# A change to a kernel

A Trainium2 kernel in Tile. Each change is traced through the code before it is run; then its result is given, and at the end why.

## The inputs

From the reference program:

~~~python
D_MODEL = 1024
BATCH = 1
SEQ = 512
DEPTH = 1
GRID_W = 64
NA_HEADS = 8
NA_HEAD_DIM = 64
NA_WIN_H_MAX = 8
NA_WIN_W = 16
NA_WIDTH = NA_HEADS * NA_HEAD_DIM
MLA_HEADS = 8
MLA_Q_RANK = 384
MLA_KV_RANK = 256
MLA_NOPE_DIM = 64
MLA_ROPE_DIM = 32
MLA_V_DIM = 64
MLA_WIDTH = MLA_HEADS * MLA_V_DIM
ROPE_BASE = 10000.0
Q_BLOCK = 128
MIX_WIDTH = NA_WIDTH + MLA_WIDTH
IN_PROJ_WIDTH = 3 * NA_WIDTH + MLA_Q_RANK + MLA_KV_RANK + MLA_ROPE_DIM
PEER_HEADS = 8
PEER_N_KEYS = 128
PEER_N_EXPERTS = PEER_N_KEYS * PEER_N_KEYS
PEER_KEY_DIM = 256
PEER_TOPK = 16
PEER_CHUNK = 128
PLE_DIM = 256
DN_ALPHA = float((2 * DEPTH) ** 0.25)
DN_BETA = float((8 * DEPTH) ** -0.25)
LN_EPS = 1e-5
kernel_name = "hybrid_na_mla_peer_deepnorm_block"
_drawn_inputs = setup_inputs
def setup_inputs(seed: int = 0) -> dict:
    key = jax.random.key(seed)
    ks = jax.random.split(key, 24)
    f32 = jnp.float32
    nrm = lambda k, shape, sc: jax.random.normal(k, shape, f32) * sc
    D = D_MODEL
    qd = MLA_NOPE_DIM + MLA_ROPE_DIM
    return {
        "x": nrm(ks[0], (BATCH, SEQ, D), 1.0),
        "p": nrm(ks[1], (DEPTH, BATCH, SEQ, PLE_DIM), 1.0),
        "emb_ln_g": 1.0 + nrm(ks[2], (D,), 0.02),
        "emb_ln_b": nrm(ks[3], (D,), 0.02),
        "w_in": nrm(ks[4], (DEPTH, D, IN_PROJ_WIDTH), D ** -0.5),
        "mla_q_norm_g": 1.0 + nrm(ks[5], (DEPTH, MLA_Q_RANK), 0.02),
        "mla_kv_norm_g": 1.0 + nrm(ks[6], (DEPTH, MLA_KV_RANK), 0.02),
        "w_uq": nrm(ks[7], (DEPTH, MLA_Q_RANK, MLA_HEADS * qd), MLA_Q_RANK ** -0.5),
        "w_ukv": nrm(ks[8], (DEPTH, MLA_KV_RANK, MLA_HEADS * (MLA_NOPE_DIM + MLA_V_DIM)), MLA_KV_RANK ** -0.5),
        "na_rpb": nrm(ks[9], (DEPTH, NA_HEADS, 2 * NA_WIN_H_MAX - 1, 2 * NA_WIN_W - 1), 0.5),
        "w_o": nrm(ks[10], (DEPTH, MIX_WIDTH, D), MIX_WIDTH ** -0.5 * DN_BETA),
        "ln1_g": 1.0 + nrm(ks[11], (DEPTH, D), 0.02),
        "ln1_b": nrm(ks[12], (DEPTH, D), 0.02),
        "peer_w_q": nrm(ks[13], (DEPTH, D, PEER_HEADS * PEER_KEY_DIM), D ** -0.5),
        "peer_sub_keys": nrm(ks[14], (DEPTH, 2, PEER_N_KEYS, PEER_KEY_DIM // 2), (PEER_KEY_DIM // 2) ** -0.5),
        "peer_u": nrm(ks[15], (DEPTH, PEER_N_EXPERTS, D), D ** -0.5),
        "peer_v": nrm(ks[16], (DEPTH, PEER_N_EXPERTS, D), DN_BETA * PEER_HEADS ** -0.5),
        "ple_w": nrm(ks[17], (DEPTH, PLE_DIM, D), PLE_DIM ** -0.5 * DN_BETA),
        "ple_gate_w": nrm(ks[18], (DEPTH, D, D), D ** -0.5),
        "ple_gate_b": nrm(ks[19], (DEPTH, D), 0.02),
        "ln2_g": 1.0 + nrm(ks[20], (DEPTH, D), 0.02),
        "ln2_b": nrm(ks[21], (DEPTH, D), 0.02),
    }
def setup_inputs(seed=0):
    import zlib
    import numpy as np
    out = dict(_drawn_inputs(seed))
    spreads = {}
    factors = {'mla_q_norm_g': 8.0,
     'mla_kv_norm_g': 8.0,
     'ple_gate_b': 28.182,
     'ln2_g': 8.746,
     'ln2_b': 8.128,
     'na_rpb': 4.672}
    for name, (base, spread) in spreads.items():
        noise = np.random.default_rng([zlib.crc32(name.encode()), seed]).standard_normal(out[name].shape)
        drawn = base * np.exp(spread * noise) if base else spread * noise
        out[name] = __import__('jax').numpy.asarray(drawn.astype(out[name].dtype))
    for name, factor in factors.items():
        out[name] = (out[name] * factor).astype(out[name].dtype)
    return out
~~~

## The kernel

This version passes the check below. Parts that the changes do not touch are left out, as marked.

~~~python
import math
from contextlib import ExitStack
import concourse.bass as bass
import concourse.tile as tile
from concourse import mybir
from concourse._compat import with_exitstack
from concourse.masks import make_identity
F32 = mybir.dt.float32
F32R = mybir.dt.float32r
I32 = mybir.dt.int32
F16 = mybir.dt.float16
U32 = mybir.dt.uint32
AF = mybir.ActivationFunctionType
OP = mybir.AluOpType
AX = mybir.AxisListType
PSUM = bass.MemoryType.PSUM
D = 1024
T = 512
GRID_W = 64
ROWS = 8
HEADS = 8
NK = 128
TOPK = 16
ALPHA = float(2.0 ** 0.25)
EPS = 1e-5
QD = 96
N_G = 128
N_D = T - N_G
# ... lines 29 to 34 stand in the diff
KEPT = 12
KEPT_K = 8
FIRST = 40
PACE = 1.1
AHEAD = 14.0
LAG = 6.0
BESIDE = 26
PRE = BESIDE
OWN = 1.2
OWN_G = 0.7
OWN_G_LATE = 4.0
SEAM = 7.0
WAIT = 8.4
OWN_LATE = 10.0
LATE = 0.57
OT = 8
OV = 5
W_SCALE = 32768.0
G_SPLIT = 1.0
OI_ACT = 2
SPLIT_OH, SPLIT_OJ = 1.0, 0.65
NEG = -1e30
NA_KEYS = 256
NA_FROM = (0, 64, 192, 256)
GATS = 8
NO_GATHER = 1
GE_AHEAD = 3
GES = 8
RAWS = 4
EARLY = 15
LAST_IN = {"gt1": 44, "bs0": 22, "bs1": 27}
LOW = -3.0e38
FEED_NA = 3.1
FEED_LAT = 1.1
GAP_SMALL, GAP_EDGE, GAP_SUMS, GAP_ROUTE = 96, 216, 128, 40
ROW_N = [TOPK // (a + 1) for a in range(TOPK)]
ROW_ST = [sum(ROW_N[:a]) for a in range(TOPK)]
N_CAND = sum(ROW_N)
@with_exitstack
def tile_encoder_layer(ctx: ExitStack, tc: tile.TileContext, A: dict, out: bass.AP):
    nc = tc.nc
    fixed = ctx.enter_context(tc.tile_pool(name="fixed", bufs=1))
    small = ctx.enter_context(tc.tile_pool(name="small", bufs=4))
    small.tile([128, GAP_SMALL], F32, name="gap", bufs=1)
    keep = ctx.enter_context(tc.tile_pool(name="keep", bufs=1))
    psH = ctx.enter_context(tc.tile_pool(name="psH", bufs=2, space=PSUM))
    wst = ctx.enter_context(tc.tile_pool(name="wst", bufs=2))
    dram = ctx.enter_context(tc.tile_pool(name="dram", bufs=1, space=bass.MemoryType.DRAM))
# ... lines 83 to 86 left out
    ple_dram = dram.tile([4, 128, D], F32, name="ple_dram")
# ... lines 88 to 92 left out
    def split(hi, lo, src, scale=None):
        if scale is None:
            cut = nc.scalar.copy(hi, src), nc.vector.tensor_tensor(lo, src, r32(hi), op=OP.subtract)
            for ins, prev in zip(cut, turned):
                tc.add_manual_dep(ins.ins, prev.ins.name, mybir.DependencyInfo(mybir.DependencyClass.NoSync,
                                                                               mybir.DependencyReason.DATA),
                                  reason="order")
            return cut
        else:
            nc.scalar.mul(hi, src, scale)
            nc.vector.scalar_tensor_tensor(lo, src, scale, r32(hi), op0=OP.mult, op1=OP.subtract)
    def stream(src, shape, scale=None):
        raw = wst.tile([128] + shape, F32, name="raw", bufs=3)
        nc.sync.dma_start(raw, src)
        hi = wst.tile([128] + shape, F32R, name="whi")
        lo = wst.tile([128] + shape, F32R, name="wlo")
        cut = split(hi, lo, raw, scale)
        return (hi, lo, cut[0]) if cut else (hi, lo)
# ... lines 111 to 119 left out
    def layer_norm(r, g, b, sums=None, scr=None):
# ... lines 121 to 130 left out
        else:
            neg = mu[:, 1:2]
            nc.vector.tensor_tensor(neg, sums[:, 0:1], sums[:, 1:2], op=OP.add)
            nc.vector.tensor_scalar(neg, neg, -1.0 / D, None, op0=OP.mult)
            sq = wst.tile([128, D], F32, name="raw", bufs=3) if scr is None else scr
            nc.scalar.activation(sq, r, AF.Square, bias=neg, accum_out=ss)
            nc.vector.tensor_scalar(ve, ss, 1.0 / D, EPS, op0=OP.mult, op1=OP.add)
# ... lines 138 to 145 left out
    def row_bcast(pool, src, name, bufs=1):
        t = pool.tile([128, D], F32, name=name, bufs=bufs)
        nc.sync.dma_start(t, bass.AP(tensor=src.tensor, offset=src.offset, ap=[[0, 128], [1, D]]))
        return t
    h = [keep.tile([128, D], F32, name=f"h_{c}") for c in range(4)]
    hTh = keep.tile([128, 2, 8, T // 2], F32R, name="hTh")
    hTl = keep.tile([128, 2, 8, T // 2], F32R, name="hTl")
# ... lines 153 to 156 left out
    def flat_of(t, i, n=1):
        return t.rearrange("p a b c -> p (a b c)")[:, i * T:(i + n) * T]
# ... lines 159 to 176 left out
    def transpose_to(dst_h, dst_l, src, c):
        for g in range(2):
# ... lines 179 to 184 left out
            cut = split(chunk_of(dst_h, ks, c), chunk_of(dst_l, ks, c), v)
        return cut
# ... lines 187 to 201 left out
    def run_heads(kinds, feeds, at_unit):
# ... lines 203 to 205 left out
        def step():
            while feeds:
                if next(feeds[0][1], feeds) is not feeds:
                    return True
                feeds.pop(0)
            return False
        for i in range(-2, len(ids) + 1):
            if i + 2 < len(ids):
                u = ids[i + 2]
                while feeds and feeds[0][0] <= 4 * u[0] + u[1] and step():
# ... lines 216 to 218 left out
            while fed >= 1:
                step()
                fed -= 1
            if 0 <= i < len(ids):
                kd, m, b, hh = ids[i]
                if kd:
                    pts[ids[i]] = transposed([probs.pop(ids[i])], kinds[kd][2])
                elif hh:
                    pts[kd, m, b] = transposed([probs.pop((kd, m, b, x)) for x in range(2)], kinds[kd][2])
            if i >= 2 and i % 2 == 0:
                kd, m, b, _ = ids[i - 1]
                if kd:
                    kinds[kd][1](m, b, [pts.pop((kd, m, b, hh)) for hh in range(2)])
                elif b % 2:
                    kinds[kd][1](m, b, [pts.pop((kd, m, x)) for x in (b - 1, b)])
            if i in at_unit:
                at_unit[i]()
        while step():
# ... lines 237 to 243 left out
    with tc.tile_pool(name="ln0", bufs=1, reuse_waits="tile") as ln0, \
# ... lines 245 to 247 left out
        def value_weight(kk):
            raw = wst.tile([128, 2, 512], F32, name="raw", bufs=3) if kk < 3 else ln0.tile([128, 2, 512], F32,
                                                                                         name="vraw3")
            nc.sync.dma_start(raw, A["w_in"][kk * 256:(kk + 1) * 256, 1024:1536].rearrange("(k p) n -> p k n", p=128))
            vraw.append(raw)
        vraw = []
        rows_in(0)
        wide = {n: ln0.tile([128, D], F32, name=n) for n in ("eg", "eb")}
        eg_row = ln0.tile([1, D], F32, name="egr")
        src = A["emb_ln_g"]
        nc.scalar.dma_start(eg_row, bass.AP(tensor=src.tensor, offset=src.offset, ap=[[0, 1], [1, D]]))
# ... lines 259 to 263 left out
        nc.sync.dma_start(wide["eb"], bass.AP(tensor=src.tensor, offset=src.offset, ap=[[0, 128], [1, D]]))
# ... lines 265 to 300 left out
        def norm_end(c):
            mu, ys = stats.pop(c)
# ... lines 303 to 306 left out
        def turn(c):
            out = []
            for g in range(2):
# ... lines 310 to 314 left out
                out.append((chunk_of(hTh, ks, c), chunk_of(hTl, ks, c), ps.rearrange("p (a b) -> p a b", b=128)))
            return out
        vps = {}
        def values(c, terms, ks, first=False, last=False):
            if c not in vps:
                vps[c] = ps_tile("pj")
            for k in ks:
                for x in terms:
                    nc.tensor.matmul(vps[c], chunk_of(hTl if x == "l" else hTh, k, c), (aTl if x == "w" else aTh)[:, k],
# ... lines 324 to 344 left out
        parts = turn(0)
        ple = ple_first(1)
        norm_begin(1)
        for x in parts:
            split(*x)
# ... lines 350 to 362 left out
        parts = turn(1)
        norm_begin(2)
        for x in parts:
            split(*x)
# ... lines 367 to 371 left out
        parts = turn(2)
        norm_begin(3)
        for x in parts:
            split(*x)
# ... lines 376 to 380 left out
        parts = turn(3)
        values(2, "l", range(8), last=True)
        for x in parts:
            split(*x)
# ... lines 385 to 395 left out
    def proj_steps(ps, w, m=128):
        for k in range(8):
            mm3(ps.rearrange("p (a b) -> p a b", a=2), (w[0][:, k, :m], w[1][:, k, :m]),
                (whole_of(hTh, k), whole_of(hTl, k)), k == 0, k == 7)
# ... lines 400 to 412 left out
    srcs.append(part_src(A["w_uv"], 0, 512, 2))
    for m in range(4):
        if m % 2 == 0:
            srcs.append(part_src(A["w_qr"], m // 2 * 256, 256, 3))
        srcs += [part_src(A["w_qn"], m * 128, 128, 3), part_src(A["w_uk"], m * 128, 128, 2)]
    ready = []
    def next_weight():
        w = ready.pop() if ready else stream(*srcs.pop(0))
        if srcs:
            ready.append(stream(*srcs.pop(0)))
        return w
    def latent_k(i, lat):
# ... lines 425 to 432 left out
        lat.append((cg, sq))
# ... lines 434 to 447 left out
    def latent_k_norm(lat):
# ... lines 449 to 455 left out
        for i, (cg, _) in enumerate(lat):
            nc.vector.tensor_tensor(cg, cg, bc, op=OP.mult)
            split(ckh[:, i, :], ckl[:, i, :], cg)
        yield
    sq_q = ip.tile([128, T], F32, name="sq_q", bufs=1)
    def latent_q(i):
# ... lines 462 to 464 left out
        split(cqh[:, i], cql[:, i], ps, gq[:, i:i + 1])
# ... lines 466 to 479 left out
    def rope_key():
# ... lines 481 to 488 left out
        split(krh, krl, kt)
# ... lines 490 to 495 left out
    def na_proj(m):
# ... lines 497 to 500 left out
        for hh in range(2):
            rows = slice(64 * hh, 64 * hh + 64)
            split(qh[rows, hh], ql[rows, hh], ps[rows], 0.125)
# ... lines 504 to 508 left out
        split(kh, kl, ps)
# ... lines 510 to 525 left out
    def na_product(m, b, pts):
# ... lines 527 to 536 left out
        if b == 3:
            split(aTh[:, m, :], aTl[:, m, :], na_pv.pop(m))
    kpar, qpar = {}, {}
    def latent_values():
        for par in range(2):
            for b in range(2):
                for j, store in ((0, kpar), (1, qpar)):
                    i = par * 4 + b * 2 + j
                    store[par, b] = (flat_of(hTh, i), flat_of(hTl, i))
# ... lines 546 to 567 left out
    def rope_q(r):
        w = next_weight()
        px, py = ps_tile("pj"), ps_tile("pj")
# ... lines 571 to 574 left out
        nc.vector.tensor_tensor(py, py, sinT, op=OP.mult)
        nc.vector.tensor_tensor(t1, t1, py, op=OP.add)
        split(qrh[r], qrl[r], t1)
# ... lines 578 to 581 left out
    def mla_proj(m):
# ... lines 583 to 595 left out
        for par in range(2):
# ... lines 597 to 602 left out
            for st, ps in ((qpar, psq), (kpar, psk)):
                split(st[par, b][0][rows], st[par, b][1][rows], ps[rows])
# ... lines 605 to 620 left out
    def mla_product(m, c, pts):
# ... lines 622 to 628 left out
        if c == 3:
            split(aTh[:, 4 + m, :], aTl[:, 4 + m, :], mla_pv.pop(m))
    def load_w2():
        for kk in range(4):
            raw = wst.tile([128, 2, 512], F32, name="raw", bufs=3)
            nc.sync.dma_start(raw, A["w_o"][kk * 256:(kk + 1) * 256, 512:1024].rearrange("(k p) n -> p k n", p=128))
            split(late_tiles["w2h"][:, 2 * kk:2 * kk + 2], late_tiles["w2l"][:, 2 * kk:2 * kk + 2], raw)
# ... lines 636 to 675 left out
    praw = wst.tile([128, 2, T], F32, name="raw", bufs=3)
    nc.sync.dma_start(praw, A["pT"].rearrange("(k p) t -> p k t", p=128))
    split(pTh, pTl, praw)
    ple_w = stream(A["ple_w"][:, 512:1024].rearrange("(k p) n -> p k n", p=128), [2, 512], scale=0.5)
    for c in range(4):
# ... lines 681 to 687 left out
        end_of_norm = transpose_to(hTh, hTl, h[c], c)
# ... lines 689 to 698 left out
    NGC, NDC = N_G // 128, N_D // 128
    NTG = N_D // GT
    u_rows, v_rows = A["u_rows"], A["v_rows"]
    ge_dram = dram.tile([SPILL, 128, N_U], F32, name="ge_dram")
    g_dram = dram.tile([NTG, 128, 128 * GT], F32, name="g_dram")
    pB = ctx.enter_context(tc.tile_pool(name="pB", bufs=1, reuse_waits="tile"))
    base = [pB.tile([128, D], F32, name=f"base_{c}") if c < NGC else h[c] for c in range(4)]
# ... lines 706 to 710 left out
    def expert_in(i):
# ... lines 712 to 714 left out
        for k in range(8):
            mm3(ps[:, :N_U], (u[0][:, k], u[1][:, k]), (hTh[:, 1, k, :], hTl[:, 1, k, :]), k == 0, k == 7)
# ... lines 717 to 723 left out
    pK = ctx.enter_context(tc.tile_pool(name="pK", bufs=1, reuse_waits="tile"))
# ... lines 725 to 750 left out
    h_s = rw.tile([128, D], F32, name="h_s")
    gb = rw.tile([128, D], F32, name="gb")
    for k in range(8):
        nc.gpsimd.tensor_tensor(whole[:, k, :], r32(hTh[:, 1, k, :]), r32(hTl[:, 1, k, :]), op=OP.add)
# ... lines 755 to 773 left out
    bs = [ctx.enter_context(tc.tile_pool(name="bs0", bufs=1, side="right", reuse_waits="tile")), bs1]
# ... lines 775 to 794 left out
    for g in range(16):
        if g == 6:
            tc.keep_in_program_order(nc.sync.dma_start(gb, bass.AP(
                tensor=A["gate_b"].tensor, offset=A["gate_b"].offset, ap=[[0, 128], [1, D]])))
            nc.sync.dma_start(h_s, h[NGC])
        if g == 1:
            turned.extend(end_of_norm)
# ... lines 802 to 808 left out
        if g < 2:
            first.append((w, ps))
            if g == 0:
                continue
            for lo in range(2):
                for w, ps in first:
                    for k in range(8):
                        mm3(ps[:, lo * 256:lo * 256 + 256], (w[0][:, k], w[1][:, k]),
                            (hTh[:, lo, k, :], hTl[:, lo, k, :]), k == 0, k == 7)
# ... lines 818 to 820 left out
        for k in range(8):
            mm3(ps.rearrange("p (a b) -> p a b", a=2), (w[0][:, k], w[1][:, k]), (whole_of(hTh, k), whole_of(hTl, k)),
# ... lines 823 to 825 left out
    rg = pR.enter_context(tc.tile_pool(name="rg", bufs=1, reuse_waits="tile"))
    rs = pR.enter_context(tc.tile_pool(name="rs", bufs=1, reuse_waits="tile"))
    def route(c, res):
# ... lines 829 to 835 left out
        while a < 16:
# ... lines 837 to 858 left out
        nc.vector.tensor_tensor(d1[:, 1:16], ix[:, 0, 1:16], ix[:, 0, 0:15], op=OP.subtract)
        wide = [128, 16, 16, 8]
        def by_row(x):
            return x.unsqueeze(2).to_broadcast(wide)
        def by_pick(x):
            return x.unsqueeze(1).to_broadcast(wide)
        def row_sum(m, x, out):
            p = bt.tile(wide, F16, name="oh_j")
            nc.vector.tensor_tensor(p, m, by_row(x), op=OP.mult)
            n = 8
            while n > 1:
                nc.vector.tensor_tensor(p[:, 0:n], p[:, 0:n], p[:, n:2 * n], op=OP.add)
                n //= 2
            nc.vector.tensor_tensor(out, p[:, 0], p[:, 1], op=OP.add)
        gone(3)
        m = bt.tile(wide, F16, name="oh_i")
        nc.vector.tensor_tensor(m, by_pick(at_c), by_row(start_c), op=OP.is_ge)
        yield 2.4
        e1 = rt.tile([128, 128], F32, name="e1" + own)
        gone(4)
        row_sum(m, d1, e1.rearrange("p (h k) -> p k h", k=16))
        yield 2.4
        nc.scalar.activation(gw, gw, AF.Exp)
        first_c = rt.tile([128, 16, 8], F16, name="first_c")
        gone(5)
        row_sum(m, dst_c, first_c)
        yield 2.4
        nc.vector.tensor_tensor(at_c, at_c, first_c, op=OP.subtract)
        gone(6)
        m = bt.tile(wide, F16, name="oh_i")
        nc.vector.tensor_tensor(m, by_pick(at_c), by_row(count_c), op=OP.is_equal)
        gs = rt.tile([128, 16], F32, name="gs")[:, 0:8]
        nc.vector.reduce_sum(gs, g3, axis=AX.X)
        nc.vector.reciprocal(gs, gs)
        nc.vector.tensor_tensor(g3, g3, gs.unsqueeze(2).to_broadcast([128, 8, 16]), op=OP.mult)
        yield 2.0
        e2 = rt.tile([128, 128], F32, name="e2" + own)
        row_sum(m, ix[:, 1], e2.rearrange("p (h k) -> p k h", k=16))
        if c < NGC:
            nc.vector.scalar_tensor_tensor(i_sel[:, c, :], e1, 128.0, e2, op0=OP.mult, op1=OP.add)
        res.extend((e1, e2, gw))
        yield 2.5
# ... lines 901 to 906 stand in the diff
        while due > 0:
            done = next(pe_work, 1e9)
            due -= done
        if due < -1e6:
            due = 0.0
    def build_g_split(c, e1, e2, gw):
        nonlocal due, nst
        ps = ps_tile("tr")
        for i, x in enumerate((e1, e2, gw)):
            nc.tensor.transpose(ps[:, i * 128:(i + 1) * 128], x, ident)
        due -= 0.35
        yield None
        e32 = bt.tile([128, 3, 128], F32, name="eT", bufs=1)
        ne = e32[:, 2]
        eT = e32[:, 0:2].rearrange("p a b -> p (a b)").bitcast(F16).rearrange("p (x g s t) -> p x g s t", x=2, s=2, t=OT)
        keys, wt = eT[:, 0], eT[:, 1]
        pairs = bt.tile([128, 128, 2], F16, name="ne", bufs=1)
        nc.vector.tensor_copy(keys.rearrange("p g s t -> p s g t"),
                              ps[:, 0:256].rearrange("p (s g t) -> p s g t", s=2, t=OT))
        w = ps[:, 256:384].rearrange("p (g t) -> p g t", t=OT)
        nc.scalar.mul(wt[:, :, 0], w, W_SCALE)
        nc.scalar.mul(ne, ps[:, 0:128], -1.0)
        nc.vector.tensor_copy(pairs, iota.unsqueeze(2).to_broadcast([128, 128, 2]))
        nc.vector.scalar_tensor_tensor(wt[:, :, 1], w, W_SCALE, wt[:, :, 0], op0=OP.mult, op1=OP.subtract)
        yield 1.2
        np_ = OT // 2
        def products(q, oh, oj):
            out = []
            for r in range(OT // 4):
                ps = ps_tile("tr")
                for i in range(4):
                    a, b = divmod(4 * r + i, 2)
                    for part in range(2):
                        nc.tensor.matmul(ps[:, i * 128:(i + 1) * 128], oj[:, part, a, :, b], oh[:, a, :, b],
                                         start=(part == 0), stop=(part == 1))
                out.append(ps)
            return out
        def leave(q, sums):
            nonlocal stage, nst
            if q * OT % GT == 0:
                gone(f"bs{nst % 2}")
                stage = bs[nst % 2].tile([128, 128, GT], F32, name="g_st")
                nst += 1
            for r, ps in enumerate(sums):
                x = OT * q % GT + 4 * r
                nc.scalar.mul(stage[:, :, x:x + 4], ps.rearrange("p (t i) -> p i t", t=4), 1.0 / W_SCALE)
            if (q + 1) * OT % GT == 0:
                g = (c - NGC) * (128 // GT) + q * OT // GT
# ... lines 955 to 961 stand in the diff
        for q in range(128 // OT):
            oh = bt.tile(wide, F16, name="oh_i")
            by_v = [128, 2 * np_ - OI_ACT, 128, 2]
            nc.vector.tensor_tensor(oh[:, OI_ACT:], pairs.unsqueeze(1).to_broadcast(by_v),
                                    keys[:, q].rearrange("p s (a b) -> p (s a) b", b=2)[:, OI_ACT:].unsqueeze(2)
                                    .to_broadcast(by_v), op=OP.is_equal)
            for i in range(2 * OI_ACT):
                nc.scalar.activation(oh[:, i // 2, :, i % 2], iota, AF.Abs, bias=ne[:, OT * q + i:OT * q + i + 1])
            nc.scalar.activation(oh[:, 0:OI_ACT], oh[:, 0:OI_ACT], AF.Relu, bias=1.0, scale=-1.0)
            if ahead:
                sums = products(*ahead)
                due -= G_SPLIT
            yield SPLIT_OH
            oj = bt.tile([128, 2, np_, 128, 2], F16, name="oh_j")
            for part in range(2):
                nc.vector.tensor_tensor(oj[:, part], oh[:, np_:],
                                        wt[:, q, part].rearrange("p (a b) -> p a b", b=2).unsqueeze(2)
                                        .to_broadcast([128, np_, 128, 2]), op=OP.mult)
                if part == 0:
                    yield SPLIT_OJ
            if ahead:
                leave(ahead[0], sums)
            ahead = (q, oh, oj)
            yield SPLIT_OJ
        sums = products(*ahead)
        due -= G_SPLIT
        yield 0.3
        leave(ahead[0], sums)
    def build_g(c, e1, e2, gw, first):
        nonlocal due, nst
        ps = ps_tile("tr")
        for i, x in enumerate((e1, e2, gw)):
            nc.tensor.transpose(ps[:, i * 128:(i + 1) * 128], x, ident)
        due -= 0.35
        yield None
        eT = bt.tile([128, 3, 128], F32, name="eT", bufs=1)
        nc.vector.tensor_copy(eT, ps[:, 0:384].rearrange("p (a b) -> p a b", b=128))
        yield 0.6
        ne = bt.tile([128, 128], F32, name="ne", bufs=1)
        nc.scalar.mul(ne, ps[:, 0:128], -1.0)
        def products(q, oi, oj):
            out = []
            for r in range(OT // 4):
                ps = ps_tile("tr")
                for i in range(4):
                    nc.tensor.matmul(ps[:, i * 128:(i + 1) * 128], oj[:, 4 * r + i, :], oi[:, 4 * r + i, :],
                                     start=True, stop=True)
                out.append(ps)
            return out
        def leave(q, sums):
            nonlocal stage, nst
            if q * OT % GT == 0:
                gone(f"bs{nst % 2}")
                stage = bs[nst % 2].tile([128, 128, GT], F32, name="g_st")
                nst += 1
            for r, ps in enumerate(sums):
                x = OT * q % GT + 4 * r
                nc.scalar.copy(stage[:, :, x:x + 4], ps.rearrange("p (t i) -> p i t", t=4))
            if (q + 1) * OT % GT == 0:
                g = (c - NGC) * (128 // GT) + q * OT // GT
                if c == NGC:
                    nc.scalar.copy(first_g[:, g], stage[:, SPILL:SPILL + GB, :])
# ... lines 1024 to 1030 stand in the diff
            t0 = OT * q
            oi = bt.tile([128, OT, 128], F32, name="oh_i")
            nc.vector.tensor_tensor(oi[:, 0:first], iota.unsqueeze(1).to_broadcast([128, first, 128]),
                                    eT[:, 0, t0:t0 + first].unsqueeze(2).to_broadcast([128, first, 128]),
                                    op=OP.is_equal)
            for i in range(first, OT):
                nc.scalar.activation(oi[:, i], iota, AF.Abs, bias=ne[:, t0 + i:t0 + i + 1])
            nc.scalar.activation(oi[:, first:OT], oi[:, first:OT], AF.Relu, bias=1.0, scale=-1.0)
            if ahead:
                sums = products(*ahead)
                due -= 1.8
            yield 0.15 * first
            oj = bt.tile([128, OT, 128], F32, name="oh_j")
            for i in range(OT):
                nc.vector.tensor_scalar(oj[:, i], iota, eT[:, 1, t0 + i:t0 + i + 1], eT[:, 2, t0 + i:t0 + i + 1],
                                        op0=OP.is_equal, op1=OP.mult)
                if i == OT // 2 - 1:
                    yield 0.257 * OT / 2
            if ahead:
                leave(ahead[0], sums)
            ahead = (q, oi, oj)
            yield 0.257 * OT / 2
        sums = products(*ahead)
        due -= 1.8
        yield 0.3
        leave(ahead[0], sums)
    def rows(ix, x, dots, ks):
        for k in ks:
            u = (rg if k % 5 == 2 else wst).tile([128, D], F32, name=("whi", "wlo", "row", "whi", "wlo")[k % 5], bufs=1 if k % 5 == 2 else 2)
            nc.gpsimd.indirect_dma_start(out=u[:], out_offset=None, in_=u_rows,
                                         in_offset=bass.IndirectOffsetOnAxis(ap=ix[:, k:k + 1], axis=0))
            nc.vector.tensor_tensor_reduce(u, u, x, op0=OP.mult, op1=OP.add, accum_out=dots[:, k:k + 1], scale=1.0,
                                           scalar=0.0)
            yield 1.17
    def own_rows(e1, e2, gw):
        ix = rs.tile([128, 128], I32, name="s_ix")
        nc.vector.scalar_tensor_tensor(ix, e1, 128.0, e2, op0=OP.mult, op1=OP.add)
        dots = rs.tile([128, 128], F32, name="s_dot")
        yield 0.4
        yield from rows(ix, h_s, dots, range(128))
        nc.scalar.activation(dots, dots, AF.Gelu)
# ... lines 1072 to 1080 stand in the diff
            if k in (BESIDE - 12, BESIDE - 5):
                n = len(raw)
# ... lines 1083 to 1094 stand in the diff
    gating = False
    loaded = rings = 0
    def load_u():
        nonlocal loaded, rings
        i = loaded
        if i in early:
            raw = early[i]
            if i in home_of:
                last_in[home_of[i][0]] = i
        else:
            name = next((n for n in idle if idle[n] and i <= LAST_IN[n]), None)
            if name:
                raw = idle[name].pop(0)
                home_of[i] = name, raw
                last_in[name] = i
            else:
                if sum(r[0] not in home_of and r[0] not in early for r in raws) == RAWS:
                    return False
                if rings % RAWS == RAWS - 1:
                    raw = rg.tile([128, 8, 128], F32, name="raw_u")
                else:
                    raw = wst.tile([128, 8, 128], F32, name="raw", bufs=3)
                rings += 1
            ins = nc.sync.dma_start(raw, A["uT"][i])
            if i == EARLY:
                tc.keep_in_program_order(ins)
        raws.append((i, raw))
        loaded += 1
        return True
    def fill():
        while loaded < LEAD and load_u():
            pass
    kept = []
    def leave_u(i, ps):
        k = i - SPILL
        if 0 <= k < KEPT_K:
            if k % 2 == 0:
                name = ("g_raw", "g_raw", "g_hi", "g_lo")[k // 2]
                kept.append(pK.tile([128, 2, N_U], F32, name=name, bufs=2 if k < 4 else 1))
            ge = kept[k // 2][:, k % 2]
        else:
            ge = pB.tile([128, N_U], F32, name="ge", bufs=GES)
# ... lines 1137 to 1142 left out
    def lead_block():
# ... lines 1144 to 1147 left out
        i, raw = raws.pop(0)
        ps = psH.tile([128, 512], F32, name="hp") if gating else ps_tile("mm", 4)
        for k in range(8):
            nc.tensor.matmul(ps[:, :N_U], raw[:, k], whole[:, k, :], start=(k == 0), stop=(k == 7))
            if k == 3 and last:
                leave_u(*last.pop())
            if k % 2 and tasks:
                tasks.pop(0)()
            yield PRODUCT_U
        last.append((i, ps))
        u_done = i + 1
        if i in home_of:
            name, t = home_of[i]
            idle[name].append(t)
# ... lines 1162 to 1169 left out
    def gate_raw(j):
        raw = pK.tile([128, 512], F32, name="g_raw", bufs=2)
        k = j % 8
        nc.sync.dma_start(raw, A["gate_w"][k * 128:(k + 1) * 128, j // 8 * 512:(j // 8 + 1) * 512])
        return raw
    def gate_cut(raw):
        hi = pK.tile([128, 512], F32R, name="g_hi")
        lo = pK.tile([128, 512], F32R, name="g_lo")
        return (hi, lo), [lambda: nc.scalar.copy(hi, raw),
                          on_vector(0.6, lambda: nc.vector.tensor_tensor(lo, raw, r32(hi), op=OP.subtract))]
    def gate_end(gps, hs):
# ... lines 1181 to 1194 left out
        for c in range(7):
            if c < 4:
                tasks.append(on_vector(0.6, lambda c=c: begin(c)))
            if 1 <= c < 5:
                tasks.append(lambda c=c: middle(c - 1))
            if c >= 3:
                tasks.append(on_vector(1.2, lambda c=c: end(c - 3)))
    def gate_and_leads():
        nonlocal gating
        for n in range(FIRST):
            if n == FIRST - 4:
                graw = [gate_raw(0), gate_raw(1)]
                gating = True
            if n == FIRST - 2:
                w, cut = gate_cut(graw.pop(0))
                tasks.extend([cut[0], nothing, cut[1]])
            yield from lead_block()
        for j in range(16):
            if j % 8 == 0:
                while tasks:
                    tasks.pop(0)()
                gps = [ps_tile("mm", 4) for _ in range(4)]
            k = j % 8
            for c in range(4):
                mm3(gps[c], (chunk_of(hTh, k, c), chunk_of(hTl, k, c)), w, k == 0, k == 7)
                yield PRODUCT_G
            if j + 1 < 16:
                w, cut = gate_cut(graw.pop(0))
                if j + 2 < 16:
                    graw.append(gate_raw(j + 2))
                tasks[0:0] = [cut[0], nothing, cut[1]]
            if k == 7:
                gate_end(gps, slice(j // 8 * 512, j // 8 * 512 + 512))
                yield from lead_block()
                yield from lead_block()
            yield from lead_block()
        while tasks:
            yield from lead_block()
        gating = False
        while True:
            n = len(raws)
            yield from lead_block()
            if not n and not raws:
                break
        while tasks:
            tasks.pop(0)()
        if last:
            leave_u(*last.pop())
    pe_work = gate_and_leads()
    own, own_due = None, 0.0
# ... lines 1245 to 1250 stand in the diff
                continue
            run_pe(amount)
            own_due += amount * share
            while own and own_due > 0:
                x = next(own, None)
                if x is None or not x:
                    own_due = -1e9
                    break
                run_pe(x)
                own_due -= x
    with tc.manual_schedule(engines={nc.vector.engine, nc.scalar.engine, nc.tensor.engine, nc.sync.engine,
                                     nc.gpsimd.engine}):
        fill()
        held = []
        run(route(NGC, held))
        own = own_rows(*held)
        run_pe(next(own))
        own_due = -OWN_LATE
        for c in range(NGC + 1, 4):
            res = []
            if c > NGC + 1:
                run(route(0, []), OWN)
            run(route(c, res), OWN)
            if c > NGC + 1:
                run_pe(WAIT)
            run(build_g_split(c, *res), OWN)
        own_due = 1e9
        run([0.0], 1.0)
        side = beside()
        run_pe(next(side))
        for _ in own:
            pass
        own = None
        run_pe(LAG)
        first_g = pX.tile([128, NTG, GB, GT], F32, name="gt1")
        nc.sync.dma_start(first_g[:, 128 // GT:].rearrange("p g i t -> p g (i t)"),
                          g_dram[128 // GT:, :, SPILL * GT:(SPILL + GB) * GT].rearrange("g p x -> p g x"))
        build = build_g(NGC, *held, OV)
        next(build)
        run_pe(next(side))
        own = side
        own_due = -OWN_G_LATE
# ... lines 1293 to 1298 stand in the diff
        i = order[n]
        if opens:
            if n // GB % 2 == 0:
                t = pX.tile([128, NTG, GB, GT], F32, name="gt1")
            else:
                t = pV.tile([128, NTG, GB, GT], F32, name="gt0")
        g = slice(q * NTG // 4 + (q == 1), (q + 1) * NTG // 4 - (q == 0))
        if q < 2:
            nc.scalar.copy(t[:, N_S // GT - 2 + q], g_last[q][:, i:i + GB, :])
        nc.sync.dma_start(t[:, g].rearrange("p g i t -> p g (i t)"),
                          g_dram[g, :, i * GT:(i + GB) * GT].rearrange("g p x -> p g x"))
        return t
    def block_of_u(n):
        i = n - KEPT + LEAD
        return i if LEAD <= i < 128 else None
    def in_wst(n):
        return n % 2 and KEPT + 128 - LEAD < n < 124
    def load_v(n):
        raw = wst.tile([128, D], F32, name="raw", bufs=3) if in_wst(n) else pV.tile([128, D], F32, name="v_raw", bufs=3)
        nc.sync.dma_start(raw, v_rows[order[n] * 128:(order[n] + 1) * 128, :])
        return raw
    with tc.manual_schedule(engines={nc.vector.engine, nc.scalar.engine, nc.tensor.engine, nc.sync.engine,
                                     nc.gpsimd.engine}):
        gating = True
        for _ in pe_work:
            pass
    pR.close()
# ... lines 1326 to 1332 stand in the diff
    n_gat = 0
    def gat():
        nonlocal n_gat
        name, n = (("gat", GATS - 4), ("gat_w", 2), ("gat_v", 2))[max(0, n_gat % GATS // 2 - 1)]
        n_gat += 1
        return pG.tile([128, D], F32, name=name, bufs=n)
    for name, n in (("gat_w", 2), ("gat", GATS - 4), ("gat_v", 2)):
        pG.tile([128, D], F32, name=name, bufs=n)
    def fetch_u(c, k):
        u = gat()
        nc.gpsimd.indirect_dma_start(out=u[:], out_offset=None, in_=u_rows,
                                     in_offset=bass.IndirectOffsetOnAxis(ap=i_sel[:, c, k:k + 1], axis=0))
        return u
    def gather_u(c, k, u=None):
        u = fetch_u(c, k) if u is None else u
        nc.vector.tensor_tensor_reduce(u, u, h[c], op0=OP.mult, op1=OP.add, accum_out=hdot[:, c, k:k + 1],
                                       scale=1.0, scalar=0.0)
    def gather_act(c):
        nc.scalar.activation(hdot[:, c, :], hdot[:, c, :], AF.Gelu)
        nc.vector.tensor_tensor(hdot[:, c, :], hdot[:, c, :], g_sel[:, c, :], op=OP.mult)
    def gather_v(c, k):
        u = gat()
        nc.gpsimd.indirect_dma_start(out=u[:], out_offset=None, in_=v_rows,
                                     in_offset=bass.IndirectOffsetOnAxis(ap=i_sel[:, c, k:k + 1], axis=0))
        nc.vector.scalar_tensor_tensor(base[c], u, hdot[:, c, k:k + 1], base[c], op0=OP.mult, op1=OP.add)
    def gather_steps():
        for c in range(NGC):
            for k in range(128):
                yield lambda c=c, k=k: gather_u(c, k)
            yield lambda c=c: gather_act(c)
            for k in range(128):
                yield lambda c=c, k=k: gather_v(c, k)
    def expert_out(x, c, halves=(0, 1)):
        n, ah, al, vh, vl = x
        cs = slice(c * 128, (c + 1) * 128)
        for i, (a, b) in enumerate(((ah, vh), (ah, vl), (al, vh))):
            for hf in halves:
                nc.tensor.matmul(acc[c][hf], a[:, cs], b[:, hf * 512:(hf + 1) * 512],
                                 start=(n == 0 and i == 0), stop=(n == 127 and i == 2))
    steps = list(gather_steps())
    late = []
    with tc.manual_schedule(engines={nc.vector.engine, nc.scalar.engine, nc.tensor.engine, nc.sync.engine,
                                     nc.gpsimd.engine}):
# ... lines 1376 to 1381 stand in the diff
                gt = gt_next
            if n < 128 - GB:
                for q in range(4):
                    if n % GB == (GB // 2 - 1 + q if n < KEPT + 128 - LEAD + 4 else GB - 2 + q // 2):
                        gt_next = load_g(n // GB * GB + GB, 3 - q if n < GB else q, gt_next, q == 0)
            if n not in v_cut:
                raw = v_next.pop(n, None) or load_v(n)
            if n in v_cut:
                vh, vl = v_cut[n]
                ah = pO.tile([128, N_D], F32R, name="a_hi")
                al = pO.tile([128, N_D], F32R, name="a_lo")
            elif n in (124, 125):
                vh = wst.tile([128, D], F32R, name="whi")
                vl = wst.tile([128, D], F32R, name="wlo")
# ... lines 1396 to 1402 stand in the diff
                    vh, vl = v_homes[n_home % 2]
                    n_home += 1
                ah = pO.tile([128, N_D], F32R, name="a_hi")
                al = pO.tile([128, N_D], F32R, name="a_lo")
            if 0 <= n + GE_AHEAD - (128 - SPILL) < SPILL:
                ge = pB.tile([128, N_U], F32, name="ge", bufs=GES)
                nc.sync.dma_start(ge, ge_dram[order[n + GE_AHEAD]])
                ge_t[order[n + GE_AHEAD]] = ge
            ge = ge_t.pop(i)
            a = gt[:, :, n % GB, :]
            dn = gt[:, N_S // GT:, n % GB, :]
            nc.vector.tensor_tensor(dn, dn, ge.rearrange("p (g t) -> p g t", t=GT), op=OP.mult)
# ... lines 1415 to 1424 stand in the diff
            u = block_of_u(n)
            if u:
                expert_in(u)
            if n >= NO_GATHER:
                spent += 1 if u else LATE
            upto = min(len(steps), PRE + math.ceil((len(steps) - PRE) * spent / (128 - (1 - LATE) * LEAD - 3 - NO_GATHER)))
            for f in steps[done:upto]:
                f()
            done = upto
        for c in range(NDC):
            for hf in range(2):
                for x in late:
                    expert_out(x, c, (hf,))
    turned.clear()
    lg = row_bcast(pG, A["ln2_g"], "gat", GATS - 4)
    lb = row_bcast(pG, A["ln2_b"], "gat", GATS - 4)
    for c in range(4):
        fsum = None
        if c >= NGC:
            fsum = small.tile([128, 2], F32, name="fsum", bufs=2)
            for hf in range(2):
                hs = slice(hf * 512, (hf + 1) * 512)
                nc.vector.scalar_tensor_tensor(base[c][:, hs], base[c][:, hs], 1.0, acc[c - NGC][hf], op0=OP.mult,
                                               op1=OP.add, accum_out=fsum[:, hf:hf + 1])
        layer_norm(base[c], lg, lb, fsum, pG.tile([128, D], F32, name="gat_w", bufs=2))
        nc.sync.dma_start(out[c * 128:(c + 1) * 128, :], base[c])
def _layout(inputs):
    import numpy as np
    I = {k: np.asarray(v) for k, v in inputs.items()}
    perm = np.arange(T).reshape(ROWS, GRID_W).T.reshape(-1)
    A = {}
    A["x"] = I["x"][0][perm]
    A["pT"] = I["p"][0, 0][perm].T
    for n in ("emb_ln_g", "emb_ln_b"):
        A[n] = I[n]
    for n in ("ln1_g", "ln1_b", "ln2_g", "ln2_b"):
        A[n] = I[n][0]
    A["gate_b"] = I["ple_gate_b"][0]
    w_in = I["w_in"][0]
    A["w_in"] = w_in
    A["qg"] = I["mla_q_norm_g"][0].reshape(3, 128).T
    A["kg"] = I["mla_kv_norm_g"][0].reshape(2, 128).T
# ... lines 1467 to 1509 left out
def kernel(**inputs):
# ... lines 1511 to 1519 left out
    out = nc.dram_tensor("out_0_dram", (T, D), F32, kind="ExternalOutput").ap()
# ... lines 1521 to 1524 left out
    res = np.empty((1, T, D), got.dtype)
    res[0, perm] = got
    return res
~~~

## The check

Each version is built for the chip and then run in the instruction-level simulator with its race detector on. The run must end, and the outputs must be finite and agree with the reference within bounds. A version can fail by a data race, a semaphore race, a deadlock, NaN or inf, wrong values, a read of memory that it has not written, or a refusal by the build. The simulator fills memory that was never written with NaN and refuses most reads of bytes that still belong to an earlier tile. Tile gives a tile its slot at its first write; tiles of one tag take their slots in the order in which the code first writes them, while other ready work may be reordered; a deadlock over slots is found when the kernel is built.

## Change 1, to the kernel above

~~~diff
--- before.py
+++ after.py
@@ -29,6 +29,7 @@
 N_S = 128
 N_U = N_D - N_S
 GT = 32
+G_PARTS = 4
 GB = 8
 LEAD = 104
 SPILL = 88
@@ -901,6 +902,13 @@
     due = AHEAD
     nst = 0
     g_last = []
+    parts = []
+    def send():
+        if parts:
+            g, t, x = parts.pop(0)
+            n = 128 // G_PARTS
+            nc.scalar.dma_start(g_dram[g][:, x * n * GT:(x + 1) * n * GT],
+                                t[:, x * n:(x + 1) * n].rearrange("p i t -> p (i t)"))
     def run_pe(amount):
         nonlocal due
         due += amount * PACE
@@ -955,7 +963,7 @@
                 if c == NGC and g >= N_S // GT - 2:
                     g_last.append(stage)
                 else:
-                    nc.scalar.dma_start(g_dram[g], stage.rearrange("p i t -> p (i t)"))
+                    parts.extend((g, stage, x) for x in range(G_PARTS))
         stage = None
         ahead = None
         wide = [128, 2 * np_, 128, 2]
@@ -1024,7 +1032,7 @@
                 if c == NGC and g >= N_S // GT - 2:
                     g_last.append(stage)
                 else:
-                    nc.scalar.dma_start(g_dram[g], stage.rearrange("p i t -> p (i t)"))
+                    parts.extend((g, stage, x) for x in range(G_PARTS))
         stage = None
         ahead = None
         for q in range(128 // OT):
@@ -1072,9 +1080,13 @@
         yield 0.0
         nc.vector.tensor_tensor(gw, gw, dots, op=OP.mult)
     v_cut = {}
+    v_homes = [[flat_of(t, 2 * x, 2) for t in (hTh, hTl)] for x in range(2)]
     def beside():
         nonlocal due
         raw = []
+        def cut(n):
+            split(*v_homes[n], raw[n])
+            v_cut[n] = v_homes[n]
         for k, x in enumerate(rows(i_sel[:, 0, :], h[0], hdot[:, 0, :], range(BESIDE))):
             if k == BESIDE - 12:
                 due -= SEAM
@@ -1083,12 +1095,11 @@
                 raw.append(rw.tile([128, D], F32, name="h_s" if n else "gb"))
                 nc.sync.dma_start(raw[n], v_rows[(SPILL + n) * 128:(SPILL + n + 1) * 128, :])
             yield x
-        for n in range(2):
-            hi = wst.tile([128, D], F32R, name="whi")
-            lo = wst.tile([128, D], F32R, name="wlo")
-            split(hi, lo, raw[n])
-            v_cut[n] = hi, lo
-            yield 1.2
+            if k == BESIDE - 4:
+                cut(0)
+                yield 1.2
+        cut(1)
+        yield 1.2
     PRODUCT_U, PRODUCT_G = 0.49 * N_U / 288, 0.69
     raws = []
     tasks = []
@@ -1245,6 +1256,7 @@
     def run(steps, share=0.0, n=2):
         nonlocal own_due
         for amount in steps:
+            send()
             if amount is None:
                 for _ in range(n if own else 0):
                     run_pe(next(own, 0.0))
@@ -1293,6 +1305,8 @@
         run(build, OWN_G)
         for x in own:
             run_pe(x)
+        while parts:
+            send()
         pb.close()
     order = list(range(SPILL, 128)) + list(range(SPILL))
     def load_g(n, q, t, opens):
@@ -1326,7 +1340,6 @@
     pV = ctx.enter_context(tc.tile_pool(name="pV", bufs=1, side="right", reuse_waits="tile"))
     pG = ctx.enter_context(tc.tile_pool(name="pG", bufs=1, reuse_waits="tile"))
     pO = ctx.enter_context(tc.tile_pool(name="pO", bufs=2, side="right", reuse_waits="tile"))
-    v_homes = [[flat_of(t, 2 * x, 2) for t in (hTh, hTl)] for x in range(2)]
     n_home = 0
     psA = ctx.enter_context(tc.tile_pool(name="psA", bufs=1, space=PSUM, reuse_waits="tile"))
     acc = [[psA.tile([128, 512], F32, name=f"acc{c}{hf}") for hf in range(2)] for c in range(NDC)]
@@ -1376,6 +1389,7 @@
         gt_next = first_g
         v_next = {n: load_v(n) for n in (2, 3, 4)}
     done, spent = PRE, 0
+    held_a = []
     with tc.manual_schedule(engines={nc.vector.engine, nc.sync.engine}):
         for n, i in enumerate(order):
             if n % GB == 0:
@@ -1396,7 +1410,7 @@
                 a2 = wst.tile([128, 2, N_D], F32R, name="raw", bufs=3)
                 ah, al = a2[:, 0], a2[:, 1]
             else:
-                if in_wst(n):
+                if in_wst(n) or n in (2, 3):
                     vh = wst.tile([128, D], F32R, name="whi")
                     vl = wst.tile([128, D], F32R, name="wlo")
                 else:
@@ -1415,10 +1429,23 @@
             if n not in v_cut:
                 split(vh, vl, raw)
             turned.clear()
-            cut = split(ah.rearrange("p (g t) -> p g t", t=GT), al.rearrange("p (g t) -> p g t", t=GT), a)
+            late.append((n, ah, al, vh, vl))
+            parts = [t.rearrange("p (g t) -> p g t", t=GT) for t in (ah, al)] + [a]
+            if n in v_cut:
+                held_a.append([t[:, :N_S // GT] for t in parts])
+                parts = [t[:, N_S // GT:] for t in parts]
+            cut = split(*parts)
             turned.append(cut[0])
-            late.append((n, ah, al, vh, vl))
-            if n < 124:
+            if n in v_cut:
+                for c in range(1, NDC):
+                    expert_out(late[n], c)
+                if n == 1:
+                    for x in held_a:
+                        split(*x)
+                    for x in late:
+                        expert_out(x, 0)
+                    late = []
+            elif n < 124:
                 for c in range(NDC):
                     expert_out(late[0], c)
                 late = []
~~~

### Trace

1. Diff, hunk by hunk.
 - Constant `G_PARTS = 4`.
 - `parts` list and `send()`: one quarter of a stage goes to `g_dram[g]` by `nc.scalar.dma_start`.
 - `build_g_split` and `build_g`: the immediate store of `stage` becomes four queue entries.
 - `v_homes` moves up. `beside` cuts two value blocks into hTh/hTl instead of tags whi/wlo, the first after k = 22.
 - `run` calls `send()` once per step.
 - After the beside rows, `while parts: send()` runs before `pb.close()`.
 - The old `v_homes` line is removed.
 - `held_a` is added. Blocks 2 and 3 take whi/wlo.
 - The split of `a` for n = 0, 1 is cut at `N_S // GT` = 4, and the `expert_out` calls for c = 0 are put off to n = 1.

2. Shapes in `send`. With n = 32 and GT = 32, the destination is columns x*1024 to (x+1)*1024 of a 4096-column row. The source `t[:, x*32:(x+1)*32]` is [128, 32, 32], which flattens to 1024. The four quarters cover the stage exactly. A DMA on the scalar queue from SBUF to DRAM is legal.

3. Can a stage be rewritten before its quarters are sent? A stage takes GT/OT = 4 trips of q, and each trip has three yields, so 12 calls of `send` fall between two stage ends. Four entries are gone after four of them. `bs[nst % 2]` comes round only two stages later, so the queue is empty by then in the middle of a build. The last stage of c = 2 is left over at the end of its generator and is drained by the steps of `run(route(0, []), OWN)`, which has at least five yields. That closes for c = 2.

4. The end of c = 3 is different. NGC = 1, and g = (c - 1)*4 + q*8//32, so q = 15 gives g = 8 + 3 = 11. Its `leave` is the last statement, after `yield 0.3`, and nothing is yielded after it. `parts` therefore holds (11, stage, 0..3) when `run(build_g_split(3, ...), OWN)` returns. Stage 10 ended at `leave(11)`, twelve or so yields earlier, so its entries are gone.

5. Who calls `send` next? `run([0.0], 1.0)` has one step, so it sends x = 0. Then come `side = beside()`, `run_pe(next(side))`, `for _ in own: pass` and `run_pe(LAG)`. `run_pe` only advances `pe_work`, which holds no `send`; own rows hold none either. The queue still holds x = 1, 2, 3 of g = 11.

6. Next statement: `nc.sync.dma_start(first_g[:, 128 // GT:]..., g_dram[128 // GT:, :, SPILL * GT:(SPILL + GB) * GT]...)`. The g range is 4 to 11, so g = 11 is included. Columns are 88*32 = 2816 to 96*32 = 3072. Quarter x = 2 covers 2048 to 3072, so all these columns of g = 11 lie in x = 2, which is not yet written in program order. The store is emitted only by later `send` calls inside `run(build, OWN_G)`.

7. Does anything order the read after the store? Dependencies are taken in the order in which the code issues instructions, so the later store becomes a write after the read and waits for it. No other line writes `g_dram[11]` before this point: each g has one producer, and `g_dram` is a fresh tile of a bufs=1 DRAM pool. In the old code the whole store was issued inside `leave`, ahead of this load. So the load takes 256 columns × 128 partitions of DRAM that no instruction has written.

8. Where it goes: `first_g` is `gt_next`, hence `gt` for n = 0 to 7. Its `[:, 11]` entries belong to the last 32 tokens, so `dn * ge` and the matmuls into `acc[2]` would carry the NaN fill to the output.

9. Are gate reads of hTh half 0 finished before `cut(0)` writes it? `flat_of(t, 2*x, 2)` for x = 0, 1 covers elements 0 to 2047, which is `hTh[:, 0]`, read by the gate matmuls for c = 0, 1. PE work up to the last gate matmul is 40 blocks × 8 × 0.436 = 139, plus 64 × 0.69 = 44, plus about 17 blocks = 59, in all about 243. The printed amounts up to `run_pe(LAG)` are at least about 47 for four routes, 77 for two builds, 150 for own rows and 14 for waits, or about 288. Times 1.1, plus 14, less about 33 for `due`, that gives roughly 298. The gate matmuls precede the cut in issue order, and tracked reads order them before the write. Lines 1144 to 1147 of `lead_block` are left out, but the margin is wide.

10. `expert_in` and `whole` read `hTh[:, 1]` only, so the new homes do not touch them. raw[0] is loaded at k = 14 and raw[1] at k = 21, and the cuts follow at k = 22 and after the loop.

11. Main loop. n = 0 and 1 split only groups 4 to 11 and multiply c = 1, 2. At n = 1 the held groups 0 to 3 are split, then c = 0 runs for both entries, n = 0 first, so `start` falls first in each bank. The pO pool has two slots for `a_hi`, enough for both. Blocks 2 and 3 use whi/wlo, and n = 4 takes `v_homes[0]`, whose readers ended at n = 1. Rebinding `parts` there is harmless, since `run` is not called again and the queue was emptied before `pb.close()`.

12. Weighing: the forecast rests on step 6, which is independent of timing because it follows from the order of emission. The first event expected is the load of never-written `g_dram[11]` columns. NaN in a product and an output would be its consequence, so G stands ahead of E. No race is expected, since the late store is ordered after the read. The hTh homes and the deferred products appear sound.

Verdict before the run: it reads memory that it has not written, or goes out of bounds (chance of passing: 4 in 100).

### Result

The version produced NaN or inf.

~~~text
NonfiniteError: g_dram_3024 has 32768 nan elements, 12.5%
~~~

## Trying a fix

Steps 4 to 7 found it. The 32768 NaN elements are 128 partitions by 256 columns, group 11's share of the `first_g` load; one group in eight is 12.5%. Quarter x = 2 must be queued before that load. Draining after the last `build_g_split` supplies this.

~~~diff
--- before.py
+++ after.py
@@ -1287,4 +1287,6 @@
                 run_pe(WAIT)
             run(build_g_split(c, *res), OWN)
+        while parts:
+            send()
         own_due = 1e9
         run([0.0], 1.0)
~~~

The drain issues all four quarters of group 11 before the load, so the load follows them as a tracked read after write. Groups 0 and 1 are still covered by the later drain. Four small stores leave in a row, with no new tile and no new space. The remaining risk is a hidden second fault in the hTh homes or the deferred products; the order of gate matmuls before `cut(0)` partly rests on left-out lines, but looks sound. Chance of passing: 86 in 100.

The patched version passed the check.

The pass confirms that emitting group 11's stores ahead of the `first_g` load removes the failure; the patched version was not run on a chip. It cures the fault by supplying the missing order. It gives up the spread for that one stage: its four quarters leave together, and `run([0.0], 1.0)` finds nothing to send. Any point from the build's return to the load would do. No run tested the other hunks alone. Two sentences before the run were loose. Quarter x = 2 was already queued in `parts`; it had to be issued by `send`, not merely queued, before the load. The later drain before `pb.close()` finds nothing to send: the steps of `run(build, OWN_G)` have already sent groups 0 and 1, and groups 2 and 3 stay in `g_last`.

## Why change 1 failed

The deciding rule comes from the code and from how dependencies are taken: a load can only wait for accesses issued before it, so a store issued later cannot supply its data. Before the change, the store stood in `leave` itself, so the stores of groups 4 to 11 were all issued by the end of the last `build_g_split`, ahead of the load into `first_g`.

A chip would be harmed as well: the load would take whatever DRAM held in those bytes as routing weights for the last 32 tokens of the first eight blocks. That was not run.

The trace in hindsight. The forecast was right about the failure and its cause, but its verdict named a read of unwritten memory, and the check reported NaN or inf. Step 6 decided the cause, resting on steps 4 and 5, and these hold. The failure was reported on `g_dram` itself, so the consequence traced in step 8, through `dn` and `acc[2]`, was not what the check named. The false part is in step 12, which put the report of unwritten memory ahead of NaN. Step 9 leans on left-out lines of `lead_block` and `route`, as it says for the first. The patched version's pass supports steps 9 to 11 in the simulator: it keeps the early `v_homes` cuts and the deferred c = 0 products, and adds only the drain.

To carry over. When an immediate store becomes a queue drained by later steps, count the entries left when each producer generator ends, and check that every queued store whose bytes a load reads has been issued before that load, not merely before the pool closes.
